# A change to a kernel

A Trainium2 kernel in Tile for eight cores. Each change is traced through the code before it is run; then its result is given, and at the end why.

## The inputs

From the reference program:

~~~python
D_MODEL = 1024
BATCH = 1
SEQ = 4096
DEPTH = 1
D_G = D_MODEL // 4
N_GROUPS = 5
D_MIX = N_GROUPS * D_G
N_SUB = 4
HEAD_DIM = D_G // N_SUB
CONV_A = 3
CONV_D = 31
CHUNK = 128
POOL_WINDOWS = (2, 4, 8, 16)
MEM_LEN = 256
LN_EPS = 1e-5
DEEPNORM_ALPHA = (2.0 * DEPTH) ** 0.25
DEEPNORM_BETA = (8.0 * DEPTH) ** -0.25
SPLIT_SIZES = (D_G, D_G, D_G, D_G, D_G, D_G, D_G, D_G, D_G, D_MIX)
D_IN = sum(SPLIT_SIZES)
SPLIT_OFFSETS = tuple(int(o) for o in np.cumsum(SPLIT_SIZES)[:-1])
kernel_name = "hybrid_parallel_conv_sgu_pool_conformer_memxattn"
_drawn_inputs = setup_float32
def setup_float32(seed: int = 0) -> dict:
    key = jax.random.key(0)
    ks = jax.random.split(key, 20)
    L = DEPTH
    def nrm(k, shape, scale):
        return jax.random.normal(k, shape, jnp.float32) * scale
    return {
        "x": nrm(ks[0], (BATCH, SEQ, D_MODEL), 1.0),
        "mem": nrm(ks[1], (BATCH, MEM_LEN, D_MODEL), 1.0),
        "w_in": nrm(ks[2], (L, D_MODEL, D_IN), D_MODEL ** -0.5),
        "conv_a_w": nrm(ks[3], (L, CONV_A, D_G), CONV_A ** -0.5),
        "sg_ln_g": 1.0 + nrm(ks[4], (L, D_G), 0.05),
        "sg_ln_b": nrm(ks[5], (L, D_G), 0.05),
        "sg_w": nrm(ks[6], (L, N_SUB, CHUNK, CHUNK), CHUNK ** -0.5),
        "sg_b": 1.0 + nrm(ks[7], (L, N_SUB, CHUNK), 0.1),
        "pool_w": nrm(ks[8], (L, N_SUB, HEAD_DIM, HEAD_DIM), HEAD_DIM ** -0.5),
        "pool_scale": 1.0 + nrm(ks[9], (L, D_G), 0.1),
        "cc_dw_w": nrm(ks[10], (L, CONV_D, D_G), CONV_D ** -0.5),
        "cc_dw_b": nrm(ks[11], (L, D_G), 0.02),
        "cc_ln_g": 1.0 + nrm(ks[12], (L, D_G), 0.05),
        "cc_ln_b": nrm(ks[13], (L, D_G), 0.05),
        "cc_pw_w": nrm(ks[14], (L, D_G, D_G), D_G ** -0.5),
        "w_kv": nrm(ks[15], (L, D_MODEL, 2 * D_G), D_MODEL ** -0.5),
        "w_out": nrm(ks[16], (L, D_MIX, D_MODEL), D_MIX ** -0.5 * DEEPNORM_BETA),
        "ln_g": 1.0 + nrm(ks[17], (L, D_MODEL), 0.05),
        "ln_b": nrm(ks[18], (L, D_MODEL), 0.05),
    }
def setup_float32(seed=0):
    import zlib
    import numpy as np
    out = dict(_drawn_inputs(seed))
    spreads = {}
    factors = {'mem': 4.291,
     'sg_ln_g': 51.263,
     'sg_ln_b': 44.727,
     'sg_b': 33.235,
     'pool_scale': 22.829,
     'cc_dw_b': 8.0,
     'cc_ln_g': 33.556,
     'cc_ln_b': 30.047,
     'w_kv': 4.183}
    for name, (base, spread) in spreads.items():
        noise = np.random.default_rng([zlib.crc32(name.encode()), seed]).standard_normal(out[name].shape)
        drawn = base * np.exp(spread * noise) if base else spread * noise
        out[name] = __import__('jax').numpy.asarray(drawn.astype(out[name].dtype))
    for name, factor in factors.items():
        out[name] = (out[name] * factor).astype(out[name].dtype)
    return out
def setup_inputs():
    return {k: jnp.asarray(v).astype(jnp.bfloat16) for k, v in setup_float32(0).items()}
~~~

## The kernel

This version passes the check below.

~~~python
import numpy as np
import concourse.bass as bass
import concourse.tile as tile
from concourse import mybir
from concourse.libnrt import ArmIdentity
from concourse.kernels.custom_comms.operand import get_peer_info
BF = mybir.dt.bfloat16
F32 = mybir.dt.float32
ACT = mybir.ActivationFunctionType
ALU = mybir.AluOpType
AX = mybir.AxisListType
NC = 8
T = 512
HALO = 32
D = 1024
KT = 8
EPS = 1e-5
ALPHA = 2.0 ** 0.25
N_ARMS = 256
WINDOWS = (2, 4, 8, 16)
def input_shard_spec():
    return {}
def _tables():
    tab = np.zeros((NC, 128, 36), np.float32)
    for r in range(NC):
        tab[r, :, 0] = 0.0 if r == 0 else 1.0
        for ct in range(2):
            for p in range(128):
                w = WINDOWS[2 * ct + p // 64]
                tab[r, p, 1 + ct] = 1.0 / w
                for t in range(16):
                    cnt = min(t + 1, w) if r == 0 else w
                    tab[r, p, 4 + 16 * ct + t] = w / cnt
    return tab
def kernel(tc: tile.TileContext, ins: dict, outs: list) -> None:
    nc = tc.nc
    out = outs[0]
    x = ins["x"][0]
    w_in = ins["w_in"][0].rearrange("(k p) c -> p k c", p=128)
    w_out = ins["w_out"][0].rearrange("(k p) c -> p k c", p=128)
    w_kv = ins["w_kv"][0].rearrange("(k p) c -> p k c", p=128)
    mem = ins["mem"][0].rearrange("(m p) d -> p m d", p=128)
    table = nc.inline_tensor(_tables(), name="core_table")
    from contextlib import ExitStack
    ET = mybir.EngineType
    order = {ET.PE, ET.Activation, ET.DVE, ET.Pool, ET.SP}
    with ExitStack() as es:
        es.enter_context(tc.manual_schedule(engines=order))
        const = es.enter_context(tc.sbuf_pool(name="const", bufs=1))
        work = es.enter_context(tc.sbuf_pool(name="work", bufs=2))
        ph1_ctx = tc.sbuf_pool(name="ph1", bufs=1)
        ph1 = ph1_ctx.__enter__()
        psum = es.enter_context(tc.psum_pool(name="psum", bufs=8))
        dram = es.enter_context(tc.tile_pool(name="dram", bufs=1, space=bass.MemoryType.DRAM))
        def ps(shape, dtype=F32, name="ps"):
            return psum.tile(shape, dtype, name=name, tag="ps")
        pid = nc.sync.partition_id()
        xh = ph1.tile([32, D], BF, name="xh", tag="s1")
        xn = [const.tile([128, D], BF, name=f"xn{i}") for i in range(4)]
        wi = {}
        def load_w(name, lo, hi, eng, parts=None):
            n = hi - lo
            if n == 512:
                t = const.tile([128, KT, 512], BF, name=name, tag="w8", bufs=4)
            else:
                t = const.tile([128, KT, 256], BF, name=name, tag="w4", bufs=3)
            for a, b in [(lo, hi)] if parts is None else parts:
                eng.dma_start(out=t[:, :, a - lo : b - lo], in_=w_in[:, :, a:b])
            wi[name] = (t, lo, hi)
            return t
        tab = const.tile([128, 36], F32, name="tab")
        x2 = const.tile([128, 512], BF, name="x2")
        x4 = const.tile([128, 2, 256], BF, name="x4")
        w_d = load_w("w_d", 1536, 2048, nc.scalar, [])
        nc.scalar.dma_start(out=w_d[:, :, 0:256], in_=w_in[:, :, 1536:1792])
        for i in range(4):
            nc.sync.dma_start(out=xn[i][:], in_=x[bass.ds(pid * T + 128 * i, 128), :])
            if i == 1:
                nc.sync.dma_start(out=tab[:], in_=table[bass.ds(pid, 1), :, :].rearrange("o p f -> p (o f)"))
        nc.sync.dma_start(out=xh[:], in_=x[bass.ds((pid * T + (8 * T - HALO)) % (8 * T), HALO), :])
        nc.sync.dma_start(out=w_d[:, :, 256:512], in_=w_in[:, :, 1792:2048])
        ident = const.tile([128, 128], BF, name="ident")
        nc.gpsimd.memset(ident[:], 0.0)
        nc.gpsimd.affine_select(
            out=ident[:], in_=ident[:], compare_op=ALU.not_equal, fill=1.0, base=0,
            pattern=[[-1, 128]], channel_multiplier=1,
        )
        prow = ph1.tile([48, 256], BF, name="prow")
        nc.gpsimd.memset(prow[:], 0.0)
        nc.gpsimd.dma_start(out=prow[1:32, :], in_=ins["cc_dw_w"][0])
        nc.gpsimd.dma_start(out=prow[32:35, :], in_=ins["conv_a_w"][0])
        for i, nm in enumerate(["pool_scale", "cc_dw_b", "cc_ln_g", "cc_ln_b"]):
            nc.gpsimd.dma_start(out=prow[35 + i : 36 + i, :], in_=ins[nm][:, :])
        load_w("w_xc", 1280, 1536, nc.sync)
        load_w("w_ca", 512, 768, nc.sync)
        load_w("w_xb", 0, 512, nc.sync)
        load_w("w_q", 2048, 2304, nc.sync)
        memn = ph1.tile([128, 2, D], BF, name="memn", tag="s5")
        nc.sync.dma_start(out=memn[:], in_=mem)
        wkv = const.tile([128, KT, 512], BF, name="wkv", tag="w8", bufs=4)
        nc.sync.dma_start(out=wkv[:], in_=w_kv)
        sgw = ph1.tile([128, 4, 128], BF, name="sgw")
        nc.gpsimd.dma_start(out=sgw[:], in_=ins["sg_w"][0].rearrange("h t s -> t h s"))
        sgg = const.tile([128, 256], BF, name="sgg")
        nc.gpsimd.dma_start(out=sgg[:], in_=ins["sg_ln_g"][:, :].to_broadcast([128, 256]))
        sgb = const.tile([128, 256], BF, name="sgb")
        nc.gpsimd.dma_start(out=sgb[:], in_=ins["sg_ln_b"][:, :].to_broadcast([128, 256]))
        bs = const.tile([128, 4, 128], BF, name="bs")
        nc.gpsimd.memset(bs[:], 0.0)
        nc.gpsimd.dma_start(out=bs[0:1, :, :], in_=ins["sg_b"][:, :, :])
        wpw = const.tile([128, 2, 256], BF, name="wpw")
        nc.gpsimd.dma_start(out=wpw[:], in_=ins["cc_pw_w"][0].rearrange("(k p) c -> p k c", p=128))
        pw = const.tile([128, 2, 128], BF, name="pw")
        nc.gpsimd.memset(pw[:], 0.0)
        for h in range(4):
            o = 64 * (h % 2)
            nc.gpsimd.dma_start(out=pw[o : o + 64, h // 2, o : o + 64], in_=ins["pool_w"][0, h])
        lng = const.tile([128, D], BF, name="lng")
        nc.gpsimd.dma_start(out=lng[:], in_=ins["ln_g"][:, :].to_broadcast([128, D]))
        lnb = const.tile([128, D], BF, name="lnb")
        nc.gpsimd.dma_start(out=lnb[:], in_=ins["ln_b"][:, :].to_broadcast([128, D]))
        ones = const.tile([128, 128], BF, name="ones")
        nc.gpsimd.memset(ones[:], 1.0 / 256.0)
        mhalf = const.tile([128, 4], F32, name="mhalf")
        nc.gpsimd.memset(mhalf[:], -0.5)
        ln4 = const.tile([128, 2, 256], BF, name="ln4")
        ln2 = const.tile([128, 2, 512], BF, name="ln2")
        comb = const.tile([128, 2, 128], F32, name="comb")
        epsr = const.tile([1, 2], F32, name="epsr")
        onef = const.tile([1, 128], F32, name="onef")
        def tail_consts():
            for g, lnx in ((2, ln2), (4, ln4)):
                m, w = 128 // g, D // g
                for j in range(g):
                    o = slice(m * j, m * j + m)
                    nc.gpsimd.tensor_copy(lnx[o, 0, :], lng[o, w * j : w * j + w])
                    nc.gpsimd.tensor_copy(lnx[o, 1, :], lnb[o, w * j : w * j + w])
            m64 = m32[:].unsqueeze(1).to_broadcast([128, 4, 32])
            nc.gpsimd.tensor_scalar(
                comb[:, 1, :].rearrange("p (j c) -> p j c", j=4), m64, 1.0 / D, None, ALU.mult
            )
            for a in (0, 64):
                nc.gpsimd.tensor_tensor(comb[:, 0, a : a + 64], ident[:, 0:64], ident[:, 64:128], ALU.add)
            nc.gpsimd.tensor_scalar(comb[:, 0, :], comb[:, 0, :], 1.0 / D, None, ALU.mult)
            nc.gpsimd.memset(epsr[:], 0.0)
            nc.gpsimd.memset(epsr[:, 1:2], EPS)
            nc.gpsimd.memset(onef[:], 1.0)
        one64 = const.tile([128, 64], BF, name="one64")
        nc.gpsimd.memset(one64[:], 1.0)
        xT = const.tile([128, KT, HALO + T], BF, name="xT")
        def xtrans(i):
            pt = ps([128, KT, 128], BF, name="pt")
            for k in range(KT):
                nc.tensor.transpose(pt[:, k, :], xn[i][:, 128 * k : 128 * k + 128], ident[:])
            c0 = HALO + 128 * i
            nc.vector.tensor_copy(xT[:, 0:4, c0 : c0 + 128], pt[:, 0:4, :])
            nc.scalar.copy(xT[:, 4:8, c0 : c0 + 128], pt[:, 4:8, :])
        def proj(pst, c0, t0, n):
            w, lo = next((t, lo) for t, lo, hi in wi.values() if lo <= c0 < hi)
            for k in range(KT):
                nc.tensor.matmul(
                    pst, lhsT=w[:, k, c0 - lo : c0 - lo + 128], rhs=xT[:, k, t0 : t0 + n],
                    start=(k == 0), stop=(k == KT - 1),
                )
        hb = ph1.tile([128, 2, HALO + T], BF, name="hb", tag="s4")
        hd = dram.tile([256, HALO + T], BF, name="hd")
        H4 = ph1.tile([128, 8, HALO + T], BF, name="H4")
        xtrans(0)
        xtrans(1)
        xtrans(2)
        pda = [ps([128, T], name="pda") for _ in range(2)]
        proj(pda[0][:, 0:256], 1536, HALO, 256)
        xtrans(3)
        proj(pda[1][:, 0:256], 1664, HALO, 256)
        for ct in range(2):
            proj(pda[ct][:, 256:512], 1536 + 128 * ct, HALO + 256, 256)
        xhm = ph1.tile([32, D], BF, name="xhm", tag="s2")
        nc.vector.tensor_scalar(xhm[:], xh[:], tab[0:32, 0:1], None, ALU.mult)
        th2 = ph1.tile([128, 2, HALO + T], BF, name="th", tag="s3")
        th = [th2[:, 0, :], th2[:, 1, :]]
        for ct in range(2):
            pdg = ps([128, T], name="pdg")
            proj(pdg[:], 1792 + 128 * ct, HALO, T)
            nc.scalar.activation(th[ct][:, HALO:], pdg[:], ACT.Tanh, scale=0.5)
            nc.vector.scalar_tensor_tensor(hb[:, ct, HALO:], th[ct][:, HALO:], 1.0, pda[ct][:], ALU.add, ALU.mult)
        pt = ps([128, KT, 32], BF, name="pth")
        for k in range(KT):
            nc.tensor.transpose(pt[:, k, :], xhm[:, 128 * k : 128 * k + 128], ident[0:32, 0:32])
        nc.vector.tensor_copy(xT[:, :, 0:HALO], pt[:])
        xc = ph1.tile([128, 2, HALO + T], F32, name="xc")
        for ct in (1, 0):
            pxc = ps([128, T], name="pxc")
            proj(pxc[:], 1280 + 128 * ct, HALO, T)
            nc.scalar.copy(xc[:, ct, HALO:], pxc[:])
        pp = const.tile([128, 2, 48], F32, name="pp")
        ptp = ps([128, 2, 48], BF, name="ptp")
        for ct in range(2):
            nc.tensor.transpose(ptp[:, ct, :], prow[:, 128 * ct : 128 * ct + 128], ident[0:48, 0:48])
        nc.vector.tensor_copy(pp[:], ptp[:])
        conva = lambda ct, j: pp[:, ct, 32 + j : 33 + j]
        pscale = lambda ct: pp[:, ct, 35:36]
        dwb = lambda ct: pp[:, ct, 36:37]
        ccg = lambda ct: pp[:, ct, 37:38]
        ccb = lambda ct: pp[:, ct, 38:39]
        pdh = ps([128, 2, 2, HALO], name="pdh")
        for ct in range(2):
            proj(pdh[:, ct, 0, :], 1536 + 128 * ct, 0, HALO)
            proj(pdh[:, ct, 1, :], 1792 + 128 * ct, 0, HALO)
        for ct in range(2):
            nc.scalar.activation(th[ct][:, 0:HALO], pdh[:, ct, 1, :], ACT.Tanh, scale=0.5)
            nc.vector.scalar_tensor_tensor(
                hb[:, ct, 0:HALO], th[ct][:, 0:HALO], 1.0, pdh[:, ct, 0, :], ALU.add, ALU.mult
            )
            nc.sync.dma_start(out=hd[128 * ct : 128 * ct + 128, :], in_=hb[:, ct, :])
        for j in range(2):
            nc.sync.dma_start(
                out=x2[64 * j : 64 * j + 64, :], in_=x[bass.ds(pid * T + 384, 64), 512 * j : 512 * j + 512]
            )
        for j in range(4):
            nc.sync.dma_start(
                out=x4[32 * j : 32 * j + 32, :, :],
                in_=x[bass.ds(pid * T + 448, 64), 256 * j : 256 * j + 256].rearrange("(p t) d -> t p d", t=32),
            )
        L = HALO + T - 3
        for r in range(4):
            nc.sync.dma_start(
                out=H4[32 * r : 32 * r + 32, :, 0:L],
                in_=hd[:, r : r + L].rearrange("(g c) t -> c g t", c=32),
            )
        load_w("w_uv", 768, 1280, nc.sync)
        load_w("w_g0", 3328, 3584, nc.sync)
        wo = const.tile([128, 10, D], BF, name="wo")
        nc.sync.dma_start(out=wo[:, 0:5, :], in_=w_out[:, 0:5, :])
        nc.sync.dma_start(out=wo[:, 5:10, :], in_=w_out[:, 5:10, :])
        load_w("w_g1", 2304, 2816, nc.sync)
        load_w("w_g2", 2816, 3328, nc.sync)
        y = const.tile([128, 10, T], BF, name="y")
        wps = ps([128, 8, 8], F32, name="wps")
        for r in range(4):
            for g in range(8):
                nc.tensor.matmul(
                    wps[32 * r : 32 * r + 32, g, :],
                    lhsT=prow[0:32, 32 * g : 32 * g + 32],
                    rhs=ident[0:32, r:32:4],
                    start=True, stop=True, tile_position=(0, 32 * r),
                )
        wsc = const.tile([128, 64], BF, name="wsc")
        nc.vector.tensor_scalar(wsc[:], wps[:].rearrange("p g q -> p (g q)"), 0.5, None, ALU.mult)
        m32 = const.tile([128, 32], BF, name="m32")
        nc.gpsimd.tensor_tensor(m32[:], ident[:, 0:32], ident[:, 32:64], ALU.add)
        nc.gpsimd.tensor_tensor(m32[:], m32[:], ident[:, 64:96], ALU.add)
        nc.gpsimd.tensor_tensor(m32[:], m32[:], ident[:, 96:128], ALU.add)
        W4 = ph1.tile([128, 64, 32], BF, name="W4")
        nc.vector.tensor_tensor(
            W4[:],
            m32[:].unsqueeze(1).to_broadcast([128, 64, 32]),
            wsc[:].unsqueeze(2).to_broadcast([128, 64, 32]),
            ALU.mult,
        )
        S = ph1.tile([128, 2, T], F32, name="S")
        t2 = ph1.tile([128, 2, HALO + T], F32, name="t2")
        t4 = ph1.tile([128, HALO + T], F32, name="t4")
        pch = ps([128, 2, HALO], name="pch")
        for ct in (1, 0):
            proj(pch[:, ct, :], 1280 + 128 * ct, 0, HALO)
        nc.scalar.copy(xc[:, :, 0:HALO], pch[:])
        H0 = HALO
        E_ = HALO + T
        add = lambda o, a, b: nc.gpsimd.tensor_tensor(o, a, b, ALU.add)
        lo, hi = slice(0, 64), slice(64, 128)
        add(t2[:, 1, 1:E_], xc[:, 1, 1:E_], xc[:, 1, 0 : E_ - 1])
        add(S[lo, 0, :], xc[lo, 0, H0:], xc[lo, 0, H0 - 1 : E_ - 1])
        add(t2[hi, 0, 1:E_], xc[hi, 0, 1:E_], xc[hi, 0, 0 : E_ - 1])
        add(t4[:, 3:E_], t2[:, 1, 3:E_], t2[:, 1, 1 : E_ - 2])
        add(S[hi, 0, :], t2[hi, 0, H0:], t2[hi, 0, H0 - 2 : E_ - 2])
        add(S[lo, 1, :], t4[lo, H0:], t4[lo, H0 - 4 : E_ - 4])
        add(t2[hi, 1, 7:E_], t4[hi, 7:E_], t4[hi, 3 : E_ - 4])
        add(S[hi, 1, :], t2[hi, 1, H0:], t2[hi, 1, H0 - 8 : E_ - 8])
        nc.gpsimd.tensor_tensor(
            S[:, :, 0:16], S[:, :, 0:16], tab[:, 4:36].rearrange("p (c t) -> p c t", c=2), ALU.mult
        )
        ca = ph1.tile([128, 2, HALO + T], BF, name="ca", tag="s3")
        pr = ph1.tile([128, 2, HALO + T], BF, name="pr")
        cv = ph1.tile([128, 2, T], BF, name="cv")
        pah = [None, None]
        def a_c(ct):
            pah[ct] = ps([128, 2, HALO], name="pah")
            pca = ps([128, T], name="pca")
            proj(pca[:], 512 + 128 * ct, HALO, T)
            proj(pah[ct][:, 0, :], 512 + 128 * ct, 0, HALO)
            nc.scalar.copy(ca[:, ct, HALO:], pca[:])
            nc.scalar.copy(ca[:, ct, 0:HALO], pah[ct][:, 0, :])
        def a_x(ct):
            pxa = ps([128, T], name="pxa")
            proj(pxa[:], 128 * ct, HALO, T)
            proj(pah[ct][:, 1, :], 128 * ct, 0, HALO)
            nc.vector.tensor_tensor(pr[:, ct, HALO:], ca[:, ct, HALO:], pxa[:], ALU.mult)
            nc.vector.tensor_tensor(pr[:, ct, 0:HALO], ca[:, ct, 0:HALO], pah[ct][:, 1, :], ALU.mult)
        cvt = ph1.tile([128, T], BF, name="cvt")
        def a_conv(ct):
            if ct == 0:
                nc.vector.tensor_scalar(cv[:, ct, :], pr[:, ct, H0:], conva(ct, 2), None, ALU.mult)
                for j in (1, 0):
                    o = H0 - 2 + j
                    nc.vector.scalar_tensor_tensor(
                        cv[:, ct, :], pr[:, ct, o : o + T], conva(ct, j), cv[:, ct, :], ALU.mult, ALU.add
                    )
            else:
                nc.gpsimd.tensor_scalar(cv[:, ct, :], pr[:, ct, H0:], conva(ct, 2), None, ALU.mult)
                for j in (1, 0):
                    o = H0 - 2 + j
                    nc.gpsimd.tensor_scalar(cvt[:], pr[:, ct, o : o + T], conva(ct, j), None, ALU.mult)
                    nc.gpsimd.tensor_tensor(cv[:, ct, :], cv[:, ct, :], cvt[:], ALU.add)
        def a_b(ct):
            pba = ps([128, T], name="pba")
            proj(pba[:], 256 + 128 * ct, HALO, T)
            nc.vector.tensor_tensor(y[:, ct, :], cv[:, ct, :], pba[:], ALU.mult)
        a_c(0)
        a_x(0)
        a_conv(0)
        a_b(0)
        memT = ph1.tile([128, KT, 256], BF, name="memT")
        for m in range(2):
            pt = ps([128, KT, 128], BF, name="pt")
            for k in range(KT):
                nc.tensor.transpose(pt[:, k, :], memn[:, m, 128 * k : 128 * k + 128], ident[:])
            nc.vector.tensor_copy(memT[:, 0:4, 128 * m : 128 * m + 128], pt[:, 0:4, :])
            nc.scalar.copy(memT[:, 4:8, 128 * m : 128 * m + 128], pt[:, 4:8, :])
        a_c(1)
        qT = ph1.tile([128, 2, T], BF, name="qT", tag="s1")
        for ct in range(2):
            pq = ps([128, T], name="pq")
            proj(pq[:], 2048 + 128 * ct, HALO, T)
            nc.scalar.mul(qT[:, ct, :], pq[:], 0.125)
        kT = ph1.tile([128, 2, 256], BF, name="kT")
        for ct in range(2):
            pk = ps([128, 256], name="pk")
            for k in range(KT):
                nc.tensor.matmul(
                    pk[:], lhsT=wkv[:, k, 128 * ct : 128 * ct + 128], rhs=memT[:, k, :],
                    start=(k == 0), stop=(k == KT - 1),
                )
            nc.scalar.copy(kT[:, ct, :], pk[:])
        vv = ph1.tile([128, 2, 256], BF, name="vv")
        pv = ps([128, 2, 256], name="pv")
        for m in range(2):
            for k in range(KT):
                nc.tensor.matmul(
                    pv[:, m, :], lhsT=memT[:, k, 128 * m : 128 * m + 128], rhs=wkv[:, k, 256:512],
                    start=(k == 0), stop=(k == KT - 1),
                )
        PT = ph1.tile([128, 4, 2, T], BF, name="PT")
        P_of = {}
        def scores(tt):
            sl = slice(128 * tt, 128 * tt + 128)
            pss = [ps([128, 2, 256], name="pss") for _ in range(2)]
            for ct in range(2):
                for e in range(2):
                    nc.tensor.matmul(
                        pss[e][:, ct, :], lhsT=qT[64 * e : 64 * e + 64, ct, sl],
                        rhs=kT[64 * e : 64 * e + 64, ct, :], start=True, stop=True,
                    )
            P = ph1.tile([128, 2, 2, 256], BF, name="P", bufs=3)
            nm = ph1.tile([128, 2, 2], F32, name="nm", bufs=3)
            sm = ph1.tile([128, 2, 2], F32, name="sm", bufs=3)
            for e in range(2):
                nc.vector.reduce_max(nm[:, e, :], pss[e][:], axis=AX.X, negate=True)
            P_of[tt] = (P, sm, nm, pss)
        def expo(tt):
            P, sm, nm, pss = P_of[tt]
            for e in range(2):
                for ct in range(2):
                    nc.scalar.activation(
                        P[:, e, ct, :], pss[e][:, ct, :], ACT.Exp, bias=nm[:, e, ct : ct + 1],
                        accum_out=sm[:, e, ct : ct + 1],
                    )
        def norm(tt):
            P, sm = P_of[tt][:2]
            rs = ph1.tile([128, 2, 2], F32, name="rs", bufs=2)
            nc.vector.reciprocal(rs[:], sm[:])
            for e in range(2):
                for ct in range(2):
                    nc.vector.tensor_scalar(P[:, e, ct, :], P[:, e, ct, :], rs[:, e, ct : ct + 1], None, ALU.mult)
        def ptrans(tt):
            sl = slice(128 * tt, 128 * tt + 128)
            P = P_of[tt][0]
            pT = ps([128, 4, 2, 128], BF, name="pT")
            for e in range(2):
                for ct in range(2):
                    for m in range(2):
                        nc.tensor.transpose(pT[:, 2 * ct + e, m, :], P[:, e, ct, 128 * m : 128 * m + 128], ident[:])
            nc.vector.tensor_copy(PT[:, 0:2, :, sl], pT[:, 0:2])
            nc.scalar.copy(PT[:, 2:4, :, sl], pT[:, 2:4])
        def pv_out(ct):
            pe = ps([128, T], name="pe")
            for m in range(2):
                for e in range(2):
                    h = 2 * ct + e
                    nc.tensor.matmul(
                        pe[64 * e : 64 * e + 64, :], lhsT=vv[:, m, 64 * h : 64 * h + 64], rhs=PT[:, h, m, :],
                        start=(m == 0), stop=(m == 1),
                    )
            nc.scalar.copy(y[:, 8 + ct, :], pe[:])
        vg = ph1.tile([128, 4, 256], BF, name="vg", tag="s2")
        st = const.tile([128, 4, 6], F32, name="st")
        mv = const.tile([128, 4, 2], F32, name="mv")
        rv = const.tile([128, 4], F32, name="rv")
        ug = ph1.tile([128, 2, T], BF, name="ug")
        def b_v(i):
            pvt = ps([128, 2, 256], name="pvt")
            for j in range(2):
                c0 = HALO + 128 * (2 * i + j)
                for k in range(KT):
                    nc.tensor.matmul(
                        pvt[:, j, :], lhsT=xT[:, k, c0 : c0 + 128], rhs=wi["w_uv"][0][:, k, 256:512],
                        start=(k == 0), stop=(k == KT - 1),
                    )
            return pvt
        def b_vg(i, pvt):
            nc.scalar.activation(vg[:, 2 * i : 2 * i + 2, :], pvt[:], ACT.Gelu_apprx_tanh)
        def b_stats():
            for i in range(4):
                nc.vector.bn_stats(st[:, i, :], vg[:, i, :])
                nc.vector.bn_aggr(mv[:, i, :], st[:, i, :])
            nc.vector.tensor_scalar(rv[:], mv[:, :, 1], EPS, None, ALU.add)
            nc.gpsimd.tensor_tensor(rv[:], rv[:], mhalf[:], ALU.pow)
        def b_ln():
            for i in range(4):
                nc.vector.tensor_scalar(
                    vg[:, i, :], vg[:, i, :], mv[:, i, 0:1], rv[:, i : i + 1], ALU.subtract, ALU.mult
                )
            nc.vector.tensor_tensor(vg[:], vg[:], sgg[:].unsqueeze(1).to_broadcast([128, 4, 256]), ALU.mult)
            nc.vector.tensor_tensor(vg[:], vg[:], sgb[:].unsqueeze(1).to_broadcast([128, 4, 256]), ALU.add)
        def b_u(ct):
            pu = ps([128, T], name="pu")
            proj(pu[:], 768 + 128 * ct, HALO, T)
            nc.scalar.activation(ug[:, ct, :], pu[:], ACT.Gelu_apprx_tanh)
        nc.gpsimd.affine_select(
            out=sgw[:], in_=sgw[:], compare_op=ALU.is_ge, fill=0.0, base=0,
            pattern=[[0, 4], [-1, 128]], channel_multiplier=1,
        )
        WT = ph1.tile([128, 4, 128], BF, name="WT")
        def b_w():
            pw_t = ps([128, 4, 128], BF, name="pw_t")
            for h in range(4):
                nc.tensor.transpose(pw_t[:, h, :], sgw[:, h, :], ident[:])
            nc.scalar.copy(WT[:], pw_t[:])
        def b_mix(ct):
            pm = ps([128, T], name="pm")
            for e in range(2):
                h = 2 * ct + e
                o = slice(64 * e, 64 * e + 64)
                nc.tensor.matmul(
                    pm[o, :].rearrange("p (c t) -> p c t", c=4), lhsT=one64[:],
                    rhs=bs[:, h, :].unsqueeze(1).to_broadcast([128, 4, 128]),
                    start=True, stop=False,
                )
                for c in range(4):
                    nc.tensor.matmul(
                        pm[o, 128 * c : 128 * c + 128], lhsT=vg[:, c, 64 * h : 64 * h + 64], rhs=WT[:, h, :],
                        start=False, stop=(c == 3),
                    )
            nc.vector.tensor_tensor(y[:, 2 + ct, :], pm[:], ug[:, ct, :], ALU.mult)
        cD = ph1.tile([128, 2, T], BF, name="cD", tag="s5")
        sq = ph1.tile([128, 2, T], BF, name="sq", tag="s4")
        sD = ph1.tile([128, 2, T], BF, name="sD")
        rDt = ph1.tile([128, 4], BF, name="rDt")
        def d_conv(ct):
            pc = ps([128, T], name="pc")
            for q in range(8):
                for g in range(4):
                    nc.tensor.matmul(
                        pc[32 * g : 32 * g + 32, :], lhsT=W4[:, (4 * ct + g) * 8 + q, :],
                        rhs=H4[:, 4 * ct + g, 1 + 4 * q : 1 + 4 * q + T],
                        start=(q == 0), stop=(q == 7), tile_position=(0, 32 * g),
                    )
            nc.scalar.activation(cD[:, ct, :], pc[:], ACT.Identity, bias=dwb(ct))
        def d_mean_mm():
            pmean = ps([128, T], name="pmean")
            for ct in range(2):
                nc.tensor.matmul(pmean[:], lhsT=ones[:], rhs=cD[:, ct, :], start=(ct == 0), stop=(ct == 1))
            return pmean
        def d_mean(pmean):
            for ct in range(2):
                nc.vector.tensor_tensor(cD[:, ct, :], cD[:, ct, :], pmean[:], ALU.subtract)
                nc.vector.tensor_tensor(sq[:, ct, :], cD[:, ct, :], cD[:, ct, :], ALU.mult)
        def d_var():
            pvar = ps([128, 4], name="pvar")
            for tt in range(4):
                for ct in range(2):
                    nc.tensor.matmul(
                        pvar[:, tt : tt + 1], lhsT=sq[:, ct, 128 * tt : 128 * tt + 128], rhs=ones[:, 0:1],
                        start=(ct == 0), stop=(ct == 1),
                    )
            vD = ph1.tile([128, 4], F32, name="vD")
            nc.vector.tensor_scalar(vD[:], pvar[:], EPS, None, ALU.add)
            nc.gpsimd.tensor_tensor(rDt[:], vD[:], mhalf[:], ALU.pow)
        def d_norm():
            prD = ps([128, T], name="prD")
            for tt in range(4):
                nc.tensor.matmul(
                    prD[:, 128 * tt : 128 * tt + 128], lhsT=rDt[:, tt : tt + 1].to_broadcast([128, 128]),
                    rhs=ident[:], start=True, stop=True,
                )
            for ct in range(2):
                nc.vector.tensor_tensor(cD[:, ct, :], cD[:, ct, :], prD[:], ALU.mult)
                nc.scalar.activation(sD[:, ct, :], cD[:, ct, :], ACT.Silu, scale=ccg(ct), bias=ccb(ct))
        def d_pw(ct):
            pd = ps([128, T], name="pd")
            for k in range(2):
                nc.tensor.matmul(
                    pd[:], lhsT=wpw[:, k, 128 * ct : 128 * ct + 128], rhs=sD[:, k, :],
                    start=(k == 0), stop=(k == 1),
                )
            nc.scalar.copy(y[:, 6 + ct, :], pd[:])
        tail_consts()
        pl = ph1.tile([128, 2, T], BF, name="pl")
        def c_pool(ct):
            nc.gpsimd.tensor_scalar(S[:, ct, :], S[:, ct, :], tab[:, 1 + ct : 2 + ct], None, ALU.mult)
            nc.gpsimd.tensor_tensor(pl[:, ct, :], S[:, ct, :], xc[:, ct, H0:], ALU.subtract)
        def c_mm(ct):
            pcc = ps([128, T], name="pcc")
            nc.tensor.matmul(pcc[:], lhsT=pw[:, ct, :], rhs=pl[:, ct, :], start=True, stop=True)
            nc.scalar.activation(y[:, 4 + ct, :], pcc[:], ACT.Copy, scale=pscale(ct))
        scores(0)
        expo(0)
        nc.scalar.copy(vv[:], pv[:])
        scores(1)
        expo(1)
        c_pool(1)
        c_pool(0)
        a_x(1)
        a_conv(1)
        norm(0)
        scores(2)
        expo(2)
        d_conv(0)
        norm(1)
        ptrans(0)
        scores(3)
        expo(3)
        d_conv(1)
        norm(2)
        ptrans(1)
        pv0 = b_v(0)
        b_w()
        norm(3)
        ptrans(2)
        pv1 = b_v(1)
        pmean = d_mean_mm()
        ptrans(3)
        b_vg(0, pv0)
        b_vg(1, pv1)
        d_mean(pmean)
        b_stats()
        a_b(1)
        pv_out(0)
        pv_out(1)
        b_ln()
        b_u(0)
        d_var()
        c_mm(0)
        c_mm(1)
        b_u(1)
        h = y
        def gate(b, t0, n):
            sl = slice(t0, t0 + n)
            pg = ps([128, 2, n], name="pg")
            for ct in range(2):
                c0 = 2304 + 256 * b + 128 * ct
                proj(pg[:, ct, :], c0, HALO + t0, n)
            sg = work.tile([128, 2, n], BF, name="sg", bufs=3)
            nc.scalar.activation(sg[:], pg[:], ACT.Silu)
            nc.vector.tensor_tensor(h[:, 2 * b : 2 * b + 2, sl], y[:, 2 * b : 2 * b + 2, sl], sg[:], ALU.mult)
        ORDER = [8, 9, 0, 1, 4, 5, 2, 3, 6, 7]
        z_of, q_of = {}, {}
        def outp(tt, n):
            if n == 0:
                z = work.tile([128, D], F32, name="z")
                zs = work.tile([128, D], BF, name="zs")
                su = work.tile([128, 2, 2], F32, name="su")
                mu = work.tile([128, 6], F32, name="mu")
                z_of[tt] = (z, zs, su, mu)
            z, zs, su, mu = z_of[tt]
            c = slice(512 * n, 512 * n + 512)
            po = ps([128, 512], name="po")
            for i, kk in enumerate(ORDER):
                nc.tensor.matmul(
                    po[:], lhsT=h[:, kk, 128 * tt : 128 * tt + 128], rhs=wo[:, kk, c],
                    start=(i == 0), stop=(i == 9),
                )
            nc.vector.scalar_tensor_tensor(
                z[:, c], xn[tt][:, c], ALPHA, po[:], ALU.mult, ALU.add, accum_out=su[:, n, 0:1],
            )
            nc.scalar.activation(zs[:, c], z[:, c], ACT.Square, accum_out=su[:, n, 1:2])
        def fin_a(tt):
            z, zs, su, mu = z_of[tt]
            nc.vector.tensor_tensor(mu[:, 0:2], su[:, 0, :], su[:, 1, :], ALU.add)
            nc.vector.tensor_scalar(mu[:, 0:1], mu[:, 0:1], 1.0 / D, None, ALU.mult)
            nc.vector.tensor_scalar(mu[:, 1:2], mu[:, 1:2], 1.0 / D, EPS, ALU.mult, ALU.add)
            nc.vector.tensor_scalar(mu[:, 2:3], mu[:, 0:1], mu[:, 0:1], mu[:, 1:2], ALU.mult, ALU.subtract)
            nc.vector.tensor_scalar(mu[:, 2:3], mu[:, 2:3], -1.0, EPS, ALU.mult, ALU.max)
            nc.gpsimd.tensor_tensor(mu[:, 3:4], mu[:, 2:3], mhalf[:, 0:1], ALU.pow)
            nc.vector.scalar_tensor_tensor(
                z[:, 0:512], z[:, 0:512], mu[:, 0:1], lng[:, 0:512], ALU.subtract, ALU.mult
            )
        def fin_b(tt):
            z, zs, su, mu = z_of[tt]
            a, b = slice(0, 512), slice(512, 1024)
            nc.vector.tensor_scalar(mu[:, 4:5], mu[:, 0:1], mu[:, 3:4], -1.0, ALU.mult, ALU.mult)
            nc.scalar.activation(zs[:, b], z[:, b], ACT.Identity, scale=mu[:, 3:4], bias=mu[:, 4:5])
            nc.vector.scalar_tensor_tensor(ob(tt)[:, a], z[:, a], mu[:, 3:4], lnb[:, a], ALU.mult, ALU.add)
        def fin_c(tt):
            z, zs, su, mu = z_of[tt]
            b = slice(512, 1024)
            nc.vector.tensor_tensor(zs[:, b], zs[:, b], lng[:, b], ALU.mult)
            nc.vector.tensor_tensor(ob(tt)[:, b], zs[:, b], lnb[:, b], ALU.add)
        PIECE = ((2, 384, 0), (4, 448, 512), (4, 480, 768))
        def outp_q(p):
            g, t0, _ = PIECE[p]
            m, wd = 128 // g, D // g
            xp = x2[:] if p == 0 else x4[:, p - 1, :]
            po = ps([128, wd], name="poq")
            for i, kk in enumerate(ORDER):
                for j in range(g):
                    nc.tensor.matmul(
                        po[m * j : m * j + m, :], lhsT=h[:, kk, t0 : t0 + m],
                        rhs=wo[:, kk, wd * j : wd * j + wd],
                        start=(i == 0), stop=(i == 9), tile_position=(0, m * j),
                    )
            z = work.tile([128, wd], F32, name="zq", bufs=3)
            su = work.tile([128, 2], F32, name="suq")
            w = work.tile([128, wd], F32, name="wq", bufs=3)
            nc.vector.scalar_tensor_tensor(z[:], xp, ALPHA, po[:], ALU.mult, ALU.add, accum_out=su[:, 0:1])
            nc.scalar.activation(w[:], z[:], ACT.Square, accum_out=su[:, 1:2])
            q_of[p] = (z, w, su)
        def fq_mm(p):
            g = PIECE[p][0]
            z, w, su = q_of[p]
            pst = ps([128, 2], name="pst")
            nc.tensor.matmul(pst[:], lhsT=onef[:], rhs=epsr[:], start=True, stop=False)
            nc.tensor.matmul(pst[:], lhsT=comb[:, g // 2 - 1, :], rhs=su[:], start=False, stop=True)
            q_of[p] = (z, w, pst)
        def fq_a(p):
            z, w, pst = q_of[p]
            mm = work.tile([128, 4], F32, name="mm", bufs=3)
            nc.vector.tensor_copy(mm[:, 0:2], pst[:])
            nc.vector.tensor_scalar(mm[:, 2:3], mm[:, 0:1], mm[:, 0:1], mm[:, 1:2], ALU.mult, ALU.subtract)
            nc.vector.tensor_scalar(mm[:, 2:3], mm[:, 2:3], -1.0, EPS, ALU.mult, ALU.max)
            nc.gpsimd.tensor_tensor(mm[:, 3:4], mm[:, 2:3], mhalf[:, 0:1], ALU.pow)
            q_of[p] = (z, w, mm)
        def lnx(p):
            return ln2 if PIECE[p][0] == 2 else ln4
        def fq_w(p):
            z, w, mm = q_of[p]
            nc.vector.scalar_tensor_tensor(w[:], z[:], mm[:, 0:1], lnx(p)[:, 0, :], ALU.subtract, ALU.mult)
        def fq_o(p):
            g, _, c0 = PIECE[p]
            z, w, mm = q_of[p]
            nc.vector.scalar_tensor_tensor(
                recv[:, 0, 3, c0 : c0 + D // g], w[:], mm[:, 3:4], lnx(p)[:, 1, :], ALU.mult, ALU.add
            )
        L_OF = {}
        for k in range(N_ARMS):
            a = ArmIdentity(k, n=N_ARMS)
            L_OF[(a.node_id_4, a.logical)] = a.pa
        def peer0(arm):
            return get_peer_info(arm.pa, L_OF[(arm.node_id_4, arm.logical - arm.logical % 8)])
        def arrivals(arm):
            base = arm.logical - arm.logical % 8
            p0 = L_OF[(arm.node_id_4, base)]
            return sum(
                bin(get_peer_info(L_OF[(arm.node_id_4, base + r)], p0).peer_dma_mask).count("1") for r in range(1, 8)
            )
        out_t = out[0].rearrange("(r i p) d -> i p r d", r=8, i=4)
        def exchange(cc, sem, tt, c, stores, engines):
            for arm in tc.SwitchCoreId(engines, n=N_ARMS):
                rank = arm.logical % 8
                if rank == 0:
                    cc.wait_entry_barrier(synchronizes=[])
                    cc.wait_inc(cc.sems[sem], arrivals(arm), acquire=[recv[:, 1:8, tt, c]])
                    for eng, o, i in stores:
                        eng.dma_start(out=o, in_=i)
                else:
                    pi = peer0(arm)
                    cc.remote_dma(
                        recv[:, rank, tt, c], recv[:, 0, tt, c], remote_sem=cc.sems[sem],
                        pid=pi.peer_pid, routing_id=pi.peer_routing_id, dma_engine_mask=pi.peer_dma_mask,
                    )
        def ex_tile(cc, tt, n):
            c = slice(512 * n, 512 * n + 512)
            exchange(cc, 2 * tt + n, tt, c, [(nc.sync, out_t[tt][:, :, c], recv[:, :, tt, c])], [ET.Pool, ET.SP])
        def ex_q(cc, p):
            g, t0, c0 = PIECE[p]
            m, wd = 128 // g, D // g
            c = slice(c0, c0 + wd)
            rows = out[0].rearrange("(r q) d -> q r d", r=8)[t0 : t0 + m]
            stores = []
            for j in range(g):
                eng = nc.scalar if p == 2 and j >= 2 else nc.sync
                stores.append((eng, rows[:, :, wd * j : wd * j + wd], recv[m * j : m * j + m, :, 3, c]))
            engines = [ET.Pool, ET.SP] + ([ET.Activation] if p == 2 else [])
            exchange(cc, 6 + p, 3, c, stores, engines)
        gate(4, 0, 256)
        d_norm()
        b_mix(0)
        b_mix(1)
        gate(0, 0, 256)
        gate(2, 0, 256)
        d_pw(0)
        d_pw(1)
        gate(1, 0, 256)
        gate(3, 0, 256)
        ph1_ctx.__exit__(None, None, None)
        rpool = es.enter_context(tc.sbuf_pool(name="rpool", bufs=1, reuse_waits="tile"))
        recv = rpool.tile([128, 8, 4, D], BF, name="recv")
        ob = lambda tt: recv[:, 0, tt, :]
        with tc.collective(replica_groups=[list(range(8))], sems=9, shared_outs=[recv[:, 1:8]]) as cc:
            outp(0, 0)
            outp(0, 1)
            outp(1, 0)
            fin_a(0)
            fin_b(0)
            ex_tile(cc, 0, 0)
            fin_c(0)
            ex_tile(cc, 0, 1)
            outp(1, 1)
            gate(4, 256, 128)
            fin_a(1)
            gate(0, 256, 128)
            gate(2, 256, 128)
            fin_b(1)
            gate(1, 256, 128)
            gate(3, 256, 128)
            ex_tile(cc, 1, 0)
            fin_c(1)
            ex_tile(cc, 1, 1)
            outp(2, 0)
            outp(2, 1)
            fin_a(2)
            gate(4, 384, 128)
            fin_b(2)
            ex_tile(cc, 2, 0)
            fin_c(2)
            ex_tile(cc, 2, 1)
            gate(0, 384, 128)
            gate(2, 384, 128)
            gate(1, 384, 128)
            gate(3, 384, 128)
            outp_q(0)
            outp_q(1)
            fq_mm(0)
            fq_a(0)
            fq_w(0)
            outp_q(2)
            fq_o(0)
            ex_q(cc, 0)
            fq_mm(1)
            fq_a(1)
            fq_w(1)
            fq_mm(2)
            fq_a(2)
            fq_o(1)
            fq_w(2)
            ex_q(cc, 1)
            fq_o(2)
            ex_q(cc, 2)
~~~

## The check

Each version is built for the chip and then run in the instruction-level simulator with its race detector on. The run must end, and the outputs must be finite and agree with the reference within bounds. A version can fail by a data race, a semaphore race, a deadlock, NaN or inf, wrong values, a read of memory that it has not written, or a refusal by the build. The simulator fills memory that was never written with NaN and refuses most reads of bytes that still belong to an earlier tile. Tile gives a tile its slot at its first write; tiles of one tag take their slots in the order in which the code first writes them, while other ready work may be reordered; a deadlock over slots is found when the kernel is built.

## Change 1, to the kernel above

~~~diff
--- before.py
+++ after.py
@@ -48,13 +48,13 @@
         es.enter_context(tc.manual_schedule(engines=order))
         const = es.enter_context(tc.sbuf_pool(name="const", bufs=1))
         work = es.enter_context(tc.sbuf_pool(name="work", bufs=2))
-        ph1_ctx = tc.sbuf_pool(name="ph1", bufs=1)
-        ph1 = ph1_ctx.__enter__()
+        ph1 = es.enter_context(tc.sbuf_pool(name="ph1", bufs=1))
         psum = es.enter_context(tc.psum_pool(name="psum", bufs=8))
         dram = es.enter_context(tc.tile_pool(name="dram", bufs=1, space=bass.MemoryType.DRAM))
         def ps(shape, dtype=F32, name="ps"):
             return psum.tile(shape, dtype, name=name, tag="ps")
         pid = nc.sync.partition_id()
+        recv = dram.tile([7, T, D], BF, name="recv")
         xh = ph1.tile([32, D], BF, name="xh", tag="s1")
         xn = [const.tile([128, D], BF, name=f"xn{i}") for i in range(4)]
         wi = {}
@@ -349,7 +349,7 @@
                     pv[:, m, :], lhsT=memT[:, k, 128 * m : 128 * m + 128], rhs=wkv[:, k, 256:512],
                     start=(k == 0), stop=(k == KT - 1),
                 )
-        PT = ph1.tile([128, 4, 2, T], BF, name="PT")
+        PT = ph1.tile([128, 4, 2, T], BF, name="PT", tag="s6")
         P_of = {}
         def scores(tt):
             sl = slice(128 * tt, 128 * tt + 128)
@@ -574,6 +574,8 @@
             nc.vector.tensor_tensor(h[:, 2 * b : 2 * b + 2, sl], y[:, 2 * b : 2 * b + 2, sl], sg[:], ALU.mult)
         ORDER = [8, 9, 0, 1, 4, 5, 2, 3, 6, 7]
         z_of, q_of = {}, {}
+        obs = ph1.tile([128, 4, D], BF, name="obs", tag="s6")
+        ob = [obs[:, i, :] for i in range(4)]
         def outp(tt, n):
             if n == 0:
                 z = work.tile([128, D], F32, name="z")
@@ -609,12 +611,12 @@
             a, b = slice(0, 512), slice(512, 1024)
             nc.vector.tensor_scalar(mu[:, 4:5], mu[:, 0:1], mu[:, 3:4], -1.0, ALU.mult, ALU.mult)
             nc.scalar.activation(zs[:, b], z[:, b], ACT.Identity, scale=mu[:, 3:4], bias=mu[:, 4:5])
-            nc.vector.scalar_tensor_tensor(ob(tt)[:, a], z[:, a], mu[:, 3:4], lnb[:, a], ALU.mult, ALU.add)
+            nc.vector.scalar_tensor_tensor(ob[tt][:, a], z[:, a], mu[:, 3:4], lnb[:, a], ALU.mult, ALU.add)
         def fin_c(tt):
             z, zs, su, mu = z_of[tt]
             b = slice(512, 1024)
             nc.vector.tensor_tensor(zs[:, b], zs[:, b], lng[:, b], ALU.mult)
-            nc.vector.tensor_tensor(ob(tt)[:, b], zs[:, b], lnb[:, b], ALU.add)
+            nc.vector.tensor_tensor(ob[tt][:, b], zs[:, b], lnb[:, b], ALU.add)
         PIECE = ((2, 384, 0), (4, 448, 512), (4, 480, 768))
         def outp_q(p):
             g, t0, _ = PIECE[p]
@@ -658,7 +660,7 @@
             g, _, c0 = PIECE[p]
             z, w, mm = q_of[p]
             nc.vector.scalar_tensor_tensor(
-                recv[:, 0, 3, c0 : c0 + D // g], w[:], mm[:, 3:4], lnx(p)[:, 1, :], ALU.mult, ALU.add
+                ob[3][:, c0 : c0 + D // g], w[:], mm[:, 3:4], lnx(p)[:, 1, :], ALU.mult, ALU.add
             )
         L_OF = {}
         for k in range(N_ARMS):
@@ -672,50 +674,36 @@
             return sum(
                 bin(get_peer_info(L_OF[(arm.node_id_4, base + r)], p0).peer_dma_mask).count("1") for r in range(1, 8)
             )
-        out_t = out[0].rearrange("(r i p) d -> i p r d", r=8, i=4)
-        def exchange(cc, sem, tt, c, stores, engines):
-            for arm in tc.SwitchCoreId(engines, n=N_ARMS):
+        out_r = out[0].rearrange("(r q) d -> r q d", r=8)
+        def exchange(cc, sem, src, own, dst, region):
+            for arm in tc.SwitchCoreId([ET.Pool, ET.SP], n=N_ARMS):
                 rank = arm.logical % 8
+                rows, cols = region
                 if rank == 0:
+                    nc.sync.dma_start(out=own, in_=src)
                     cc.wait_entry_barrier(synchronizes=[])
-                    cc.wait_inc(cc.sems[sem], arrivals(arm), acquire=[recv[:, 1:8, tt, c]])
-                    for eng, o, i in stores:
-                        eng.dma_start(out=o, in_=i)
+                    cc.wait_inc(cc.sems[sem], arrivals(arm), acquire=[recv[:, rows, cols]])
+                    nc.sync.dma_start(out=out_r[1:8, rows, cols], in_=recv[:, rows, cols])
                 else:
                     pi = peer0(arm)
                     cc.remote_dma(
-                        recv[:, rank, tt, c], recv[:, 0, tt, c], remote_sem=cc.sems[sem],
+                        dst(rank - 1), src, remote_sem=cc.sems[sem],
                         pid=pi.peer_pid, routing_id=pi.peer_routing_id, dma_engine_mask=pi.peer_dma_mask,
                     )
         def ex_tile(cc, tt, n):
             c = slice(512 * n, 512 * n + 512)
-            exchange(cc, 2 * tt + n, tt, c, [(nc.sync, out_t[tt][:, :, c], recv[:, :, tt, c])], [ET.Pool, ET.SP])
+            q = slice(128 * tt, 128 * tt + 128)
+            exchange(cc, 2 * tt + n, ob[tt][:, c], out_r[0, q, c], lambda r: recv[r, q, c], (q, c))
         def ex_q(cc, p):
             g, t0, c0 = PIECE[p]
             m, wd = 128 // g, D // g
-            c = slice(c0, c0 + wd)
-            rows = out[0].rearrange("(r q) d -> q r d", r=8)[t0 : t0 + m]
-            stores = []
-            for j in range(g):
-                eng = nc.scalar if p == 2 and j >= 2 else nc.sync
-                stores.append((eng, rows[:, :, wd * j : wd * j + wd], recv[m * j : m * j + m, :, 3, c]))
-            engines = [ET.Pool, ET.SP] + ([ET.Activation] if p == 2 else [])
-            exchange(cc, 6 + p, 3, c, stores, engines)
-        gate(4, 0, 256)
-        d_norm()
-        b_mix(0)
-        b_mix(1)
-        gate(0, 0, 256)
-        gate(2, 0, 256)
-        d_pw(0)
-        d_pw(1)
-        gate(1, 0, 256)
-        gate(3, 0, 256)
-        ph1_ctx.__exit__(None, None, None)
-        rpool = es.enter_context(tc.sbuf_pool(name="rpool", bufs=1, reuse_waits="tile"))
-        recv = rpool.tile([128, 8, 4, D], BF, name="recv")
-        ob = lambda tt: recv[:, 0, tt, :]
-        with tc.collective(replica_groups=[list(range(8))], sems=9, shared_outs=[recv[:, 1:8]]) as cc:
+            q = slice(t0, t0 + m)
+            split = lambda ap: ap.rearrange("t (j c) -> j t c", j=g)
+            exchange(
+                cc, 6 + p, ob[3][:, c0 : c0 + wd], split(out_r[0, q, :]),
+                lambda r: split(recv[r, q, :]), (q, slice(0, D)),
+            )
+        with tc.collective(replica_groups=[list(range(8))], sems=9, shared_outs=[recv[:, :, :]]) as cc:
             outp(0, 0)
             outp(0, 1)
             outp(1, 0)
~~~

### Trace

1. The diff, hunk by hunk.
 - Pools: `ph1` now stays open to the end. `recv` becomes a DRAM tile `[7, T, D]`, BF, instead of an SBUF tile `[128, 8, 4, D]`.
 - `PT` gets `tag="s6"`.
 - A new `obs` `[128, 4, D]`, BF, in `ph1`, tag `s6`; `ob` is a list of four slices.
 - `fin_b`, `fin_c` and `fq_o` write `ob[tt]` or `ob[3]` in place of `recv[:, 0, ...]`.
 - `exchange` takes `src, own, dst, region`. Rank 0 stores its own part, waits, then copies `recv` DRAM to `out` DRAM. Other ranks send SBUF to DRAM.
 - `ex_tile` and `ex_q` pass the new operands. `ACT` leaves the engine list.
 - Ten calls before the collective are removed: `gate(4, 0, 256)`, `d_norm()`, `b_mix(0)`, `b_mix(1)`, `gate(0, 0, 256)`, `gate(2, 0, 256)`, `d_pw(0)`, `d_pw(1)`, `gate(1, 0, 256)`, `gate(3, 0, 256)`. The pool exit and `rpool` go too.
 - `shared_outs=[recv[:, :, :]]`.

2. Space. Per partition, the old `recv` took 8·4·1024·2 = 65536 bytes, reusing the area of the closed `ph1`. Now nothing replaces it in SBUF except `obs`, 4·1024·2 = 8192 bytes. `PT` is 4·2·512·2 = 8192 bytes, so the shared `s6` slot does not grow. `const`, `work` and `ph1` were open together before. The check closes.

3. The `s6` slot. Does `obs` take its slot while `PT` is still read? `PT` is written by `ptrans(0)` to `ptrans(3)` and last read in `pv_out(1)`. The first write of `obs` is in `fin_b(0)`, inside the collective and after `pv_out(1)` in code order. `pv_out` depends on nothing from `obs`, so the release of `PT` comes without a cycle. The suspicion closes at `nc.scalar.copy(y[:, 8 + ct, :], pe[:])`, which only consumes `pe`.

4. `ob` names. `ob[tt][:, a]` writes columns 0:512 in `fin_b`, and `ob[tt][:, b]` writes 512:1024 in `fin_c`. `ex_tile(cc, 0, 0)` follows `fin_b(0)` and reads columns 0:512; `ex_tile(cc, 0, 1)` follows `fin_c(0)`. For the pieces, `ob[3]` receives 0:512, 512:768 and 768:1024 from `fq_o(0)`, `fq_o(1)` and `fq_o(2)`, each before its `ex_q`. No read precedes its write.

5. Indices of the exchange. `out_r` is `[8, 512, 1024]`. For tile 0, half 0, `recv[r, 0:128, 0:512]` with r = 0..6 for ranks 1..7 is `[128, 512]`, equal to the source. Rank 7 uses `recv[6]`, inside `[7, T, D]`. The middle trip, tile 1 half 1, uses rows 128:256, columns 512:1024. The last piece uses rows 480:512 and all 1024 columns. The three pieces cover rows 384:448, 448:480 and 480:512, so regions do not overlap.

6. Shapes in `ex_q`. For piece 0, g = 2, m = 64: `split(out_r[0, 384:448, :])` is `[2, 64, 512]` and the source is `ob[3][:, 0:512]`, `[128, 512]`. Partition 64·j + t goes to row t, column block j, which is how `outp_q` lays it out. The element counts agree, 65536 each, and the traversal order agrees. The ranks of the two patterns differ. Whether the builder accepts a 3-D pattern against a 2-D one is not decided by the printed lines; it stays a small doubt. For pieces 1 and 2 it is `[4, 32, 256]` against `[128, 256]`, the same form.

7. Semaphores. Nine are declared, indices 2·tt + n = 0..5 and 6 + p = 6..8, each used by one exchange. `arrivals(arm)` still sums the peer mask bits and `wait_inc` still waits for that sum. Every transfer still names `cc.sems[sem]`. The added own-part store precedes the entry wait and needs only `src`. It writes `out_r[0]`, while the collected copy writes `out_r[1:8]`, so the two do not meet. The DMA that reads `recv` follows a `wait_inc` which acquires exactly that region. The Trainium skill's DMA page asks for a wait on the first DMA's full completion before a DMA reads what it wrote; that is this wait.

8. Removed `ACT` from the switch. Both remaining stores are on `nc.sync`, and the remote send uses the Pool and SP list as before. No store on `nc.scalar` remains in `exchange`. This closes.

9. The removed calls. Are they placed again elsewhere? The last hunk shows `-` on all ten, and its `+` lines go from the `exchange` call straight to `with tc.collective(...)`. The header counts 36 new lines. Counting context and `+` lines: 19 up to the closing parenthesis of `remote_dma`, 13 more through the end of `ex_q`, one `with`, three `outp` lines, 36 in all. No earlier hunk adds a `gate`, `b_mix` or `d_pw`. The calls are gone.

10. Who writes `y` now? `y` is `[128, 10, T]`.
 - Blocks 0 and 1: `a_b(0)`, `a_b(1)`.
 - Blocks 4 and 5: `c_mm`.
 - Blocks 8 and 9: `pv_out`.
 - Blocks 2 and 3: only `nc.vector.tensor_tensor(y[:, 2 + ct, :], pm[:], ug[:, ct, :], ALU.mult)` in `b_mix`, never called.
 - Blocks 6 and 7: only `nc.scalar.copy(y[:, 6 + ct, :], pd[:])` in `d_pw`, never called.

 `h = y`, and `gate` only multiplies existing `y` by `sg`; it supplies no first value. So blocks 2, 3, 6 and 7 are never written before a read.

11. The first reader. `outp(0, 0)` walks `ORDER = [8, 9, 0, 1, 4, 5, 2, 3, 6, 7]` with `lhsT=h[:, kk, 0:128]`. Trips i = 0..5 read blocks 8, 9, 0, 1, 4 and 5, which are finite though not gated for columns 0:256. Trip i = 6 reads `h[:, 2, 0:128]`, bytes never written. They are not old bytes of another tile: `y` comes from `const` under its own default name, with `bufs=1`, so its slot held no earlier tile. The simulator supplies NaN there, not a refusal for an earlier tile's bytes.

12. Spread. The matmul contracts over 128 partitions with NaN in `lhsT`, so `po` becomes NaN. `z[:, 0:512]`, `su`, `mu` and `ob[0]` follow. `gate(1, 256, 128)` later multiplies NaN in `y[:, 2:4, 256:384]` by `sg`, which keeps it NaN. The last pieces read columns 384:512 of the same blocks, also NaN. Every row of the output is affected.

13. Were the missing gates alone to matter, rows 0:256 of each core would be finite but wrong. That is hidden by the NaN.

14. Does the removal leave a stalled wait? Within the printed code `rDt`, `ug` and `WT` lose their readers, and `sD` is never written. No wait line names them, and releases of tiles without readers block nothing. No cycle appears.

15. Weighing. The unwritten `y` blocks 2, 3, 6 and 7 are read on every schedule, from the seventh matmul of `outp(0, 0)` on, before any exchange. The shape rank in `ex_q` is only a possible refusal. The missing gating ranks behind the NaN. The same fault could be named a read of unwritten memory, but since the tile has its slot and fresh bytes carry NaN, the first thing expected to be met is NaN in `po`, on the way to the output. The forecast is a failure by NaN.

Verdict before the run: it produces NaN or inf (chance of passing: 2 in 100).

### Result

The version read memory that it had not written, or went out of bounds.

~~~text
concourse.bass_interp.WorkerFailure: Worker process crashed during simulation: 1 (exit code 1), 2 (exit code 1), 3 (exit code 1), 4 (exit code 1), 5 (exit code 1), 6 (exit code 1), 7 (exit code 1), 8 (exit code 1)
Worker 1 raised RuntimeError: Attempt to read data for sbuf tensor y_390 (id: 51) accessed memory that's uninitialized
(The other workers' errors are in this exception's `raised`, and on stderr.)
~~~

## Trying a fix

Steps 9 to 11 found this fault; only the label differs: the simulator refuses the read of `y_390` in all 8 workers instead of carrying NaN onward. The repair restores all ten calls, in their old order before the collective, since the missing gates of step 13 would give wrong values.

~~~diff
--- before.py
+++ after.py
@@ -704,4 +704,14 @@
                 lambda r: split(recv[r, q, :]), (q, slice(0, D)),
             )
+        gate(4, 0, 256)
+        d_norm()
+        b_mix(0)
+        b_mix(1)
+        gate(0, 0, 256)
+        gate(2, 0, 256)
+        d_pw(0)
+        d_pw(1)
+        gate(1, 0, 256)
+        gate(3, 0, 256)
         with tc.collective(replica_groups=[list(range(8))], sems=9, shared_outs=[recv[:, :, :]]) as cc:
             outp(0, 0)
~~~

`b_mix` and `d_pw` write blocks 2, 3, 6 and 7 before their gates and before `outp(0, 0)`, and columns 0:256 of all ten blocks are gated again. The calls keep their passing order and add no tile that the passing kernel did not have. The DRAM exchange was built, but the first fault may have hidden a race or a wrong count in it, above all in the three split pieces. That is the remaining risk. Chance of passing: 83 in 100.

The patched version passed the check.

The patched version passed in the simulator; it was not run on a chip. The run confirms that the ten calls suffice and that the DRAM exchange and its split pieces hold with them. The patch cures the fault, adds no order beyond the original's and gives up no part of the exchange. The try's "in all 8 workers" is too wide: eight crashed, but the message prints only worker 1's error, which names `y_390`.

## Why change 1 failed

The rule comes from the message: a plain matmul's read of SBUF bytes never written stops the run. Before the change, `b_mix` and `d_pw` filled their four blocks of `y` ahead of the collective. By the code a chip would be harmed too: two of the five branches would enter the output product as leftover bytes, and columns 0:256 would go ungated.

The trace in hindsight. The trace had the cause right, but not the form of failure: the run stopped at the read, with no NaN reported. Steps 9 and 10 decided it; the recount of 36 lines (19, 13, 1 and 3) holds.

Step 11, "The simulator supplies NaN there", is false as to the outcome: the message refuses the read as uninitialized. Step 12, "`po` becomes NaN", and step 15, "the first thing expected to be met is NaN in `po`", therefore fail.

Step 6 left the 3-D against 2-D operands open; the patched version keeps them and passes, so they build. Step 13's missing gates were a real second fault, absent from the patched version; its "hidden by the NaN" is false, since the refused read hid them. Step 7's "`wait_inc` still waits for that sum" is loose: the call only declares the count, and it is the later read of the acquired `recv` region that waits for it; the order that the step draws from it stands.

To carry over. When a change moves or rewrites a block that also holds calls filling a shared tile, list every slice of that tile and find its first writer among the remaining calls. In this simulator, expect an unwritten SBUF slice to be refused when a plain matmul reads it rather than carried on as NaN.
